# A change to a kernel

A Trainium2 kernel in Tile for eight cores. Each change is traced through the code before it is run; then its result is given, and at the end why.

## The inputs

From the reference program:

~~~python
D_MODEL = 2048
BATCH = 1
SEQ = 512
DEPTH = 1
NORM_EPS = 1e-6
N_BRANCH = 4
BRANCH_WIDTH = D_MODEL // 2
NUM_BUCKETS = 32
MAX_DISTANCE = 128
A_QK_DIM = 64
A_V_DIM = 2 * A_QK_DIM
A_HEADS = BRANCH_WIDTH // A_V_DIM
A_WIDTH = A_HEADS * A_V_DIM
Q_BLOCK = 128
B_HEAD_DIM = 64
B_HEADS = BRANCH_WIDTH // B_HEAD_DIM
B_KV_HEADS = B_HEADS // 4
B_WIDTH = B_HEADS * B_HEAD_DIM
WINDOW = 128
C_HEAD_DIM = 64
C_HEADS = BRANCH_WIDTH // C_HEAD_DIM
C_WIDTH = C_HEADS * C_HEAD_DIM
C_GROUPS = 2
C_STATE = 128
C_CONV = 4
CHUNK = 128
C_CONV_CH = C_WIDTH + 2 * C_GROUPS * C_STATE
D_WIDTH = BRANCH_WIDTH
D_CONV = 31
IN_SPLITS = (
    2 * A_HEADS * A_QK_DIM, 2 * A_HEADS * A_QK_DIM, A_WIDTH, A_WIDTH,
    B_WIDTH, B_KV_HEADS * B_HEAD_DIM, B_KV_HEADS * B_HEAD_DIM, B_WIDTH,
    C_CONV_CH, C_HEADS, C_WIDTH,
    2 * D_WIDTH, D_WIDTH,
    N_BRANCH * D_MODEL,
)
N_IN = sum(IN_SPLITS)
kernel_name = "hybrid_diffattn_swa_ssd_conformer"
_first_inputs = setup_float32
~~~

The reference program's inputs, by name, type and shape, before any split over the cores:

~~~text
x: bfloat16 [1, 512, 2048]
norm_w: bfloat16 [1, 2048]
w_in: bfloat16 [1, 2048, 20496]
diff_lambda: bfloat16 [1, 4, 64]
diff_subln_w: bfloat16 [1, 128]
swa_sinks: bfloat16 [1, 16]
ssd_conv_w: bfloat16 [1, 4, 1536]
ssd_conv_b: bfloat16 [1, 1536]
ssd_dt_bias: bfloat16 [1, 16]
ssd_a_log: bfloat16 [1, 16]
ssd_d: bfloat16 [1, 16]
ssd_norm_w: bfloat16 [1, 1024]
conf_conv_w: bfloat16 [1, 31, 1024]
conf_conv_b: bfloat16 [1, 1024]
conf_ln_w: bfloat16 [1, 1024]
conf_ln_b: bfloat16 [1, 1024]
w_branch: bfloat16 [1, 4, 1024, 2048]
w_out: bfloat16 [1, 2048, 2048]
rel_bias: bfloat16 [32, 24]
final_norm_w: bfloat16 [2048]
~~~

## The kernel

This version passes the check below.

~~~python
import math
import ml_dtypes
import numpy as np
import concourse.bass as bass
from concourse import mybir
from concourse.libnrt import ArmIdentity
from concourse.replica_groups import dma_engine_bitmask_d2d, get_dma_mask_from_physical
BF = mybir.dt.bfloat16
F32 = mybir.dt.float32
F16 = mybir.dt.float16
E = mybir.EngineType
ACT = mybir.ActivationFunctionType
OP = mybir.AluOpType
AX = mybir.AxisListType
NEG = -1.0e30
GROUPS = [list(range(8))]
ALL8 = ("core_a", "core_b", "hbm")
O_AQ, O_AK, O_AV, O_AG = 0, 1024, 2048, 3072
O_BQ, O_BK, O_BV, O_BG = 4096, 5120, 5376, 5632
O_CX, O_CB, O_CC, O_DT, O_CZ = 6656, 7680, 7936, 8192, 8208
O_DV, O_DGT, O_DG, O_MG = 9232, 10256, 11280, 12304
def input_shard_spec():
    return {
        "w_branch": (None, None, None, ALL8),
        "conf_conv_w": (None, None, ALL8),
        "conf_conv_b": (None, ALL8),
        "conf_ln_w": (None, ALL8),
        "conf_ln_b": (None, ALL8),
        "ssd_norm_w": (None, ALL8),
        "swa_sinks": (None, ALL8),
        "ssd_dt_bias": (None, ALL8),
        "ssd_a_log": (None, ALL8),
        "ssd_d": (None, ALL8),
    }
def _bucket(d):
    n = np.maximum(d, 0)
    nf = np.maximum(n, 1).astype(np.float32)
    large = 16 + (np.log(nf / np.float32(16)) / np.float32(math.log(8.0)) * np.float32(16)).astype(np.int32)
    large = np.minimum(large, 31)
    return np.where(n < 16, n, large)
def _onehot(dist, valid):
    m = np.zeros((33, dist.shape[0]), np.float32)
    b = _bucket(dist)
    for v in range(dist.shape[0]):
        m[b[v] if valid[v] else 32, v] = 1.0
    return m
def kernel(tc, ins, outs):
    nc = tc.nc
    bf = ml_dtypes.bfloat16
    ar = np.arange(128)
    eye = np.eye(128, dtype=np.float32)
    dA = 511 - np.arange(640)
    dB = 255 - np.arange(384)
    cb_np = np.concatenate([eye, eye[::-1], np.where(ar[None, :] < ar[:, None], NEG, 0.0), np.ones((128, 128))], axis=1)
    c_bf = nc.inline_tensor(cb_np.astype(bf), name="c_bf")
    c2_np = np.zeros((128, 1280), np.float32)
    c2_np[0:33, 0:1024] = np.concatenate([_onehot(dA, dA >= 0), _onehot(dB, (dB >= 0) & (dB < 128))], axis=1)
    c2_np[:, 1024:1152] = ar[:, None] <= ar[None, :]
    c2_np[:, 1152:1280] = ar[:, None] % 32 == ar[None, :] % 32
    c_2 = nc.inline_tensor(c2_np.astype(bf), name="c_2")
    selg = np.zeros((2, 8), np.float32)
    selg[0, :4] = 1.0
    selg[1, 4:] = 1.0
    c_sel = nc.inline_tensor(selg, name="c_sel")
    x, w_in = ins["x"], ins["w_in"]
    out = outs[0]
    pid = nc.sync.partition_id()
    gid = nc.gpsimd.partition_id()
    stt = nc.vector.scalar_tensor_tensor
    mm = nc.tensor.matmul
    from contextlib import ExitStack
    with ExitStack() as es:
        cst = es.enter_context(tc.sbuf_pool(name="cst", bufs=1))
        wp = es.enter_context(tc.sbuf_pool(name="wp", bufs=9))
        sb = es.enter_context(tc.sbuf_pool(name="sb", bufs=1))
        sb2 = es.enter_context(tc.sbuf_pool(name="sb2", bufs=2))
        pj = es.enter_context(tc.psum_pool(name="pj", bufs=2))
        pa = es.enter_context(tc.psum_pool(name="pa", bufs=1))
        px = es.enter_context(tc.psum_pool(name="px", bufs=4))
        dr = es.enter_context(tc.tile_pool(name="dr", bufs=1, space=bass.MemoryType.DRAM))
        xts = [sb.tile([128, 2048], BF, name="xt", tag="x4", bufs=4) for _ in range(4)]
        xv = x[0].rearrange("(t p) d -> p t d", p=128)
        for t in range(3):
            nc.sync.dma_start(out=xts[t][:], in_=xv[:, t, :])
        cbf = cst.tile([128, 512], BF, name="cbf")
        nc.scalar.dma_start(out=cbf[:], in_=c_bf[:, :])
        ident, jrev, mneg, ones_bf = cbf[:, 0:128], cbf[:, 128:256], cbf[:, 256:384], cbf[:, 384:512]
        nwr = cst.tile([16, 128], BF, name="nwr")
        nc.scalar.dma_start(out=nwr[:], in_=ins["norm_w"][0].rearrange("(k p) -> k p", p=128))
        wv = w_in[0].rearrange("(k p) n -> p k n", p=128)
        prow = cst.tile([46, 128], BF, name="prow")
        nc.gpsimd.memset(prow[:], 0.0)
        small = [(prow[0:31, :], ins["conf_conv_w"][0])]
        for off, r, n in ((pid * 64 + 1024, 1, 64), (pid * 128, 0, 128)):
            small.append((prow[34 + 4 * r:38 + 4 * r, 0:n], ins["ssd_conv_w"][0][:, bass.ds(off, n)]))
            small.append((prow[42 + r:43 + r, 0:n], ins["ssd_conv_b"][:, bass.ds(off, n)]))
        for r, nm in ((31, "conf_conv_b"), (32, "conf_ln_w"), (33, "conf_ln_b"), (44, "diff_subln_w"), (45, "ssd_norm_w")):
            small.append((prow[r:r + 1, :], ins[nm][:, :]))
        hs = cst.tile([128, 4, 2], BF, name="hs")
        for j, nm in ((1, "ssd_dt_bias"), (2, "ssd_a_log"), (0, "swa_sinks"), (3, "ssd_d")):
            small.append((hs[:, j, :], ins[nm][:, :].partition_broadcast(128)))
        tab = cst.tile([33, 3], BF, name="tab")
        small.append((tab[0:32, 0:1], ins["rel_bias"][:, bass.ds(pid, 1)]))
        small.append((tab[0:32, 1:3], ins["rel_bias"][:, bass.ds(pid * 2 + 8, 2)]))
        c2 = cst.tile([128, 1280], BF, name="c2")
        small.append((c2[:], c_2[:, :]))
        lamr = cst.tile([128, 4, 64], BF, name="lamr")
        small.append((lamr[:], ins["diff_lambda"][0].partition_broadcast(128)))
        sel = cst.tile([128, 8], F32, name="sel")
        small.append((sel[:], c_sel[bass.ds(pid // 4, 1), :].partition_broadcast(128)))
        def load(o, i, n=8, slip=True):
            step = o.shape[1] // n
            for h in range(n):
                nc.sync.dma_start(out=o[:, step * h:step * h + step], in_=i[:, step * h:step * h + step])
                if small and slip:
                    a, b = small.pop(0)
                    nc.sync.dma_start(out=a, in_=b)
        def load_w(col):
            w = wp.tile([128, 16, 128], BF, name="w", tag="w")
            load(w, wv[:, :, bass.ds(col, 128)], 4 if small else 8)
            return w
        def load_mg(b):
            if b < 2:
                w = wp.tile([128, 16, 256], BF, name="wq", tag="wq", bufs=2)
            else:
                w = cst.tile([128, 16, 256], BF, name="wq", tag="yall%d" % (b - 2))
            load(w, wv[:, :, bass.ds(pid * 256 + (O_MG + b * 2048), 256)], 4 if b == 0 else 8, b > 0)
            return w
        wMG = [load_mg(0)]
        nc.sync.dma_start(out=xts[3][:], in_=xv[:, 3, :])
        wCM = wp.tile([128, 16, 128], BF, name="w", tag="w")
        load(wCM[:, :, 0:64], wv[:, :, bass.ds(pid * 64 + O_CB, 64)], 2)
        load(wCM[:, :, 64:128], wv[:, :, bass.ds(pid * 64 + O_BK, 64)], 2)
        wDV, wDG = load_w(pid * 128 + O_DV), load_w(pid * 128 + O_DGT)
        wCX = load_w(pid * 128 + O_CX)
        wtm = wp.tile([128, 16, 130], BF, name="wtm", bufs=1)
        nc.sync.dma_start(out=wtm[:, :, 0:2], in_=wv[:, :, bass.ds(pid * 2 + O_DT, 2)])
        load(wtm[:, :, 2:130], wv[:, :, bass.ds(pid * 128 + O_AV, 128)])
        wAQ, wAK = load_w(pid * 128 + O_AQ), load_w(pid * 128 + O_AK)
        wCZ, wDg, wAG = load_w(pid * 128 + O_CZ), load_w(pid * 128 + O_DG), load_w(pid * 128 + O_AG)
        wBQ, wBG = load_w(pid * 128 + O_BQ), load_w(pid * 128 + O_BG)
        wMG += [load_mg(1), load_mg(2), load_mg(3)]
        wb = []
        for b in range(4):
            w = wp.tile([128, 8, 256], BF, name="wb", tag="w")
            load(w, ins["w_branch"][0, b].rearrange("(k p) d -> p k d", p=128), 4)
            wb.append(w)
        wo = {}
        wov = ins["w_out"][0]
        nhalf = cst.tile([128, 1], F32, name="nhalf")
        nc.gpsimd.memset(nhalf[:], -0.5)
        one = cst.tile([128, 1], F32, name="one")
        nc.gpsimd.memset(one[:], 1.0)
        nw = cst.tile([128, 16], F32, name="nw")
        hT = [cst.tile([128, 8, 512], BF, name="hT%d" % i) for i in range(2)]
        gts = [cst.tile([128, 4, 512], F16, name="gts%d" % d) for d in range(2)]
        pg = [pj.tile([128, 512], F32, name="ps", tag="ps") for _ in range(2)]
        SP = 1792
        sst = [cst.tile([128, 4], F32, name="ss%d" % t) for t in range(4)]
        xns = []
        def sums(t):
            scr = sb2.tile([128, SP], BF, name="scr", bufs=1)
            scv = sb2.tile([128, 2048 - SP], BF, name="scv", bufs=1)
            nc.scalar.activation(scr[:], xts[t][:, 0:SP], ACT.Square, accum_out=sst[t][:, 0:1])
            stt(scv[:], xts[t][:, SP:2048], 1.0, xts[t][:, SP:2048], OP.mult, OP.mult, accum_out=sst[t][:, 1:2])
        def rstd(t):
            ss = sst[t]
            stt(ss[:, 2:3], ss[:, 0:1], 2048e-6, ss[:, 1:2], OP.add, OP.add)
            nc.gpsimd.tensor_tensor(ss[:, 3:4], ss[:, 2:3], nhalf[:], OP.pow)
        def norm(t):
            xn = sb2.tile([128, 2048], BF, name="xn", tag="xn")
            nc.vector.tensor_scalar(xn[:], xts[t][:], sst[t][:, 3:4], math.sqrt(2048.0), OP.mult, OP.mult)
            xns.append(xn)
        def flip(t, mid=lambda: None):
            ts = slice(t * 128, t * 128 + 128)
            for k0, n in ((0, 8), (8, 4), (12, 4)):
                if k0 == 8:
                    mid()
                pt = px.tile([128, 8, 128], BF, name="pt", tag="x")
                for k in range(n):
                    nc.tensor.transpose(pt[:, k, :], xns[t][:, (k0 + k) * 128:(k0 + k) * 128 + 128], ident)
                if k0 == 8:
                    for k in range(n):
                        nc.scalar.activation(hT[1][:, k, ts], pt[:, k, :], ACT.Copy, scale=nw[:, k0 + k:k0 + k + 1])
                else:
                    nc.vector.tensor_tensor(hT[k0 // 8][:, k0 % 8:k0 % 8 + n, ts], pt[:, 0:n, :], nw[:, k0:k0 + n].unsqueeze(2).to_broadcast([128, n, 128]), OP.mult)
        def mg0(t):
            for d in range(2):
                for k in range(16):
                    mm(pg[d][:, t * 128:t * 128 + 128], lhsT=wMG[0][:, k, d * 128:d * 128 + 128], rhs=hT[k // 8][:, k % 8, t * 128:t * 128 + 128],
                       start=(k == 0), stop=(k == 15))
        with tc.manual_schedule(engines={E.PE, E.DVE, E.Activation, E.Pool}):
            warm = cst.tile([128, 512], BF, name="warm", tag="yall3")
            nc.vector.memset(warm[:], 0.0)
            pw = px.tile([128, 512], F32, name="pw", tag="x")
            def keep_warm(n):
                for _ in range(n):
                    mm(pw[:], lhsT=warm[:, 0:128], rhs=warm[:], start=True, stop=True)
            keep_warm(11)
            sums(0)
            pn = px.tile([128, 16], BF, name="pn", tag="x")
            nc.tensor.transpose(pn[:], nwr[:], ident[0:16, 0:16])
            rstd(0)
            nc.vector.tensor_copy(nw[:], pn[:])
            keep_warm(5)
            sums(1)
            norm(0)
            rstd(1)
            sums(2)
            norm(1)
            flip(0, lambda: rstd(2))
            norm(2)
            keep_warm(3)
            flip(1)
            mg0(0)
            sums(3)
            flip(2, lambda: rstd(3))
            mg0(1)
            norm(3)
            mg0(2)
            flip(3)
            mg0(3)
        for d in range(2):
            nc.scalar.activation(gts[d][:, 0, :], pg[d][:], ACT.Tanh, scale=0.5)
        ohc = c2[0:33, 0:1024]
        nc.gpsimd.memset(tab[32:33, :], NEG)
        utri = cst.tile([128, 128], F32, name="utri")
        p2 = cst.tile([128, 128], F32, name="p2")
        ones_f = cst.tile([128, 128], F32, name="ones_f")
        nc.gpsimd.memset(ones_f[:], 1.0)
        pp = px.tile([128, 46], BF, name="pp", tag="x")
        nc.tensor.transpose(pp[:], prow[:], ident[0:46, 0:46])
        par = cst.tile([128, 46], F32, name="par")
        nc.vector.tensor_copy(par[:], pp[:])
        parh = cst.tile([128, 46], F32, name="parh")
        nc.vector.tensor_scalar(parh[:], par[:], 0.5, None, OP.mult)
        wA = cst.tile([128, 1], F32, name="wA")
        nc.vector.tensor_scalar(wA[:], par[:, 44:45], 0.5 * 0.8, None, OP.mult)
        hsf = cst.tile([128, 4, 2], F32, name="hsf")
        nsink = cst.tile([128, 2], F32, name="nsink")
        dskf = cst.tile([128, 1], F32, name="dskf")
        aneg = cst.tile([128, 2], F32, name="aneg")
        nlam = cst.tile([128, 1], F32, name="nlam")
        TA = cst.tile([128, 512], BF, name="TA")
        TB = cst.tile([128, 2, 256], BF, name="TB")
        def small2():
            nc.vector.tensor_copy(hsf[:], hs[:])
            nc.vector.tensor_scalar(nsink[:], hsf[:, 0, :], -1.0, None, OP.mult)
            for h in range(2):
                nc.vector.tensor_copy(dskf[64 * h:64 * h + 64, :], hsf[64 * h:64 * h + 64, 3, h:h + 1])
            nc.vector.tensor_copy(utri[:], c2[:, 1024:1152])
            nc.vector.tensor_copy(p2[:], c2[:, 1152:1280])
            nc.scalar.activation(aneg[:], hsf[:, 2, :], ACT.Exp)
            lp = cst.tile([128, 2, 64], F32, name="lp")
            lv = lamr[:].rearrange("p (a b) d -> p a b d", b=2)
            nc.vector.tensor_tensor(lp[:], lv[:, :, 0, :], lv[:, :, 1, :], OP.mult)
            ls = cst.tile([128, 2], F32, name="ls")
            nc.vector.tensor_reduce(ls[:], lp[:], axis=AX.X, op=OP.add)
            le = cst.tile([128, 2], F32, name="le")
            nc.scalar.activation(le[:], ls[:], ACT.Exp)
            stt(nlam[:], le[:, 1:2], -0.2, le[:, 0:1], OP.add, OP.subtract)
            gv = dr.tile([3, 1024], BF, name="gv")
            gsb = sb2.tile([3, 1024], BF, name="gsb", tag="xn")
            for j in range(2):
                pb = px.tile([3, 512], F32, name="pb", tag="x")
                mm(pb[:], lhsT=tab[:], rhs=ohc[:, j * 512:j * 512 + 512], start=True, stop=True)
                nc.scalar.copy(gsb[:, j * 512:j * 512 + 512], pb[:])
            nc.gpsimd.dma_start(out=gv[:], in_=gsb[:])
            def overlap(row, col, n):
                a = gv[row:row + 1, col:col + n]
                return bass.AP(a.tensor, a.offset, [[1, 128], [1, n]])
            nc.gpsimd.dma_start(out=TA[:], in_=overlap(0, 0, 512))
            for h in range(2):
                nc.gpsimd.dma_start(out=TB[:, h, :], in_=overlap(1 + h, 640, 256))
        done = set()
        bg = []
        def drain(n):
            for _ in range(min(n, len(bg))):
                bg.pop(0)()
        def ptile(name, w, evac):
            ps = pj.tile([128, 512], F32, name="ps", tag="ps")
            for k in range(16):
                mm(ps[:], lhsT=w[:, k, :], rhs=hT[k // 8][:, k % 8, :], start=(k == 0), stop=(k == 15))
                if k in (3, 7, 11):
                    drain(1)
                    yield
            evac(ps)
            done.add(name)
            drain(1)
            yield
        def run(g):
            for _ in g:
                pass
        def silu2(dst):
            def f(ps):
                t = sb2.tile([128, 512], F16, name="th", tag="th")
                nc.scalar.activation(t[:], ps[:], ACT.Tanh, scale=0.5)
                stt(dst[:], t[:], 1.0, ps[:], OP.add, OP.mult)
            return f
        def conv4(ps, P, wc, bcol, dst):
            pd = sb2.tile([128, 515], BF, name="pd", tag="pd")
            nc.gpsimd.memset(pd[:, 0:3], 0.0)
            nc.scalar.copy(pd[0:P, 3:515], ps[0:P, :])
            u = [sb2.tile([128, 512], F32, name="cu%d" % i, tag="f2", bufs=6) for i in range(2)]
            nc.vector.tensor_scalar(u[0][0:P], pd[0:P, 0:512], parh[0:P, wc:wc + 1], parh[0:P, bcol:bcol + 1], OP.mult, OP.add)
            for q in range(1, 4):
                stt(u[q % 2][0:P], pd[0:P, q:q + 512], parh[0:P, wc + q:wc + q + 1], u[(q + 1) % 2][0:P], OP.mult, OP.add)
            t = sb2.tile([128, 512], F16, name="th", tag="th")
            nc.scalar.activation(t[0:P], u[1][0:P], ACT.Tanh)
            stt(dst[0:P, :], t[0:P], 1.0, u[1][0:P], OP.add, OP.mult)
        cml = sb.tile([128, 512], BF, name="cml")
        cg = cst.tile([128, 8, 512], BF, name="cg", tag="yall3")
        bckv = sb.tile([128, 4, 512], BF, name="bckv", tag="x4", bufs=4)
        cBC, kvT = bckv[:, 0:2, :], bckv[:, 2:4, :]
        def allgather(dst, src):
            with tc.collective(replica_groups=GROUPS, shared_outs=[dst], sems=1) as cc:
                inc = cc.remote_dma_broadcast_einops(dst, src, remote_sem=cc.sems[0], repeat="R p f -> S p R f")
                cc.wait_inc(cc.sems[0], inc, acquire=[dst])
        def evCM(ps):
            nc.scalar.copy(cml[64:128, :], ps[64:128, :])
            conv4(ps, 64, 38, 43, cml)
            allgather(cg[:], cml[:])
            cgv = cg[:].rearrange("p (j r) f -> p j r f", j=2)
            for s in range(2):
                nc.gpsimd.dma_start(out=cBC[64 * s:64 * s + 64, :, :], in_=cgv[0:64, :, bass.ds(gid // 4 * 2 + s, 1), :].rearrange("p j r f -> p j (r f)"))
                nc.gpsimd.dma_start(out=kvT[64 * s:64 * s + 64, :, :], in_=cgv[64:128, :, bass.ds(gid // 2, 1), :].rearrange("p j r f -> p j (r f)"))
        cx = sb.tile([128, 512], BF, name="cx")
        run(ptile("CM", wCM, evCM))
        dv = sb.tile([128, 512], BF, name="dv")
        hp = sb.tile([128, 30 + 512], BF, name="hp")
        dac2 = sb.tile([128, 2, 512], F32, name="dacc", tag="x4", bufs=4)
        dacc = [dac2[:, i, :] for i in range(2)]
        dc = dacc[0]
        def evDG(ps):
            tg = sb2.tile([128, 512], F16, name="th", tag="th")
            nc.scalar.activation(tg[:], ps[:], ACT.Tanh, scale=0.5)
            nc.gpsimd.memset(hp[:, 0:30], 0.0)
            stt(hp[:, 30:542], tg[:], 1.0, dv[:], OP.add, OP.mult)
            bg.append(lambda: nc.vector.tensor_scalar(dacc[0], hp[:, 0:512], parh[:, 0:1], par[:, 31:32], OP.mult, OP.add))
            for j in range(1, 31):
                bg.append(lambda j=j: stt(dacc[j % 2], hp[:, j:j + 512], parh[:, j:j + 1], dacc[(j + 1) % 2], OP.mult, OP.add))
        run(ptile("DV", wDV, lambda ps: nc.scalar.copy(dv[:], ps[:])))
        run(ptile("DG", wDG, evDG))
        run(ptile("CX", wCX, lambda ps: conv4(ps, 128, 34, 42, cx)))
        small2()
        vA = sb.tile([128, 4, 128], BF, name="vA")
        vB = sb.tile([128, 4, 64], BF, name="vB")
        dtr = sb.tile([128, 4, 2], F32, name="dtr")
        for t in range(4):
            ps = pj.tile([128, 512], F32, name="ps", tag="ps")
            for k in range(16):
                mm(ps[:, 0:130], lhsT=hT[k // 8][:, k % 8, t * 128:t * 128 + 128], rhs=wtm[:, k, :], start=(k == 0), stop=(k == 15))
            nc.vector.tensor_tensor(dtr[:, t, :], ps[:, 0:2], hsf[:, 1, :], OP.add)
            nc.scalar.copy(vA[:, t, :], ps[:, 2:130])
            drain(1)
        dta = sb.tile([128, 4, 2], F32, name="dta")
        nc.vector.tensor_scalar(dta[:], dtr[:], -1.0, None, OP.mult)
        nc.vector.tensor_tensor(dta[:], dta[:], dtr[:], OP.min)
        nc.scalar.activation(dta[:], dta[:], ACT.Exp)
        nc.scalar.activation(dta[:], dta[:], ACT.Ln, bias=one[:, 0:1])
        dtt = sb.tile([128, 4, 2], F32, name="dtt")
        stt(dtt[:], dtr[:], 0.0, dta[:], OP.max, OP.add)
        da = sb.tile([128, 4, 2], F32, name="da")
        stt(da[:], dtt[:], -1.0, aneg[:].unsqueeze(1).to_broadcast([128, 4, 2]), OP.mult, OP.mult)
        s2z = sb.tile([128, 512], BF, name="s2z")
        s2a = sb.tile([128, 512], BF, name="s2a")
        s2b = sb.tile([128, 512], BF, name="s2b")
        s2d = sb.tile([128, 512], BF, name="s2d")
        yall = [cst.tile([128, 8, 512], BF, name="yall%d" % b) for b in range(3)]
        stat = sb.tile([128, 3, 4], F32, name="stat")
        statr = sb.tile([128, 8, 12], F32, name="statr")
        def colsum(js):
            p = px.tile([128, 3, 4], F32, name="cs", tag="x")
            for j, src in js:
                for t in range(4):
                    mm(p[:, j, t:t + 1], lhsT=src[:, t * 128:t * 128 + 128], rhs=ones_bf[:, 0:1], start=True, stop=True)
            lo, hi = js[0][0], js[-1][0] + 1
            nc.vector.tensor_copy(stat[:, lo:hi, :], p[:, lo:hi, :])
        ygs = sb.tile([128, 1024], F32, name="ygs", tag="x4", bufs=4)
        yg, sts = ygs[:, 0:512], ygs[:, 512:896].rearrange("p (c n) -> p c n", c=3)
        cB, cC = cBC[:, 0, :], cBC[:, 1, :]
        def mixC():
            pc = px.tile([128, 2, 8], F32, name="pc", tag="x")
            dav = da[:].rearrange("p c h -> p (c h)")
            mm(pc[:, 0, :], lhsT=utri, rhs=dav, start=True, stop=True)
            mm(pc[:, 1, :], lhsT=ones_f, rhs=dav, start=True, stop=True)
            acum = sb.tile([128, 4, 2], F32, name="acum")
            nc.vector.tensor_copy(acum[:].rearrange("p c h -> p (c h)"), pc[:, 0, :])
            dst = sb.tile([128, 4, 2], F32, name="dst")
            nc.vector.tensor_tensor(dst[:].rearrange("p c h -> p (c h)"), pc[:, 1, :], acum[:].rearrange("p c h -> p (c h)"), OP.subtract)
            nc.scalar.activation(dst[:], dst[:], ACT.Exp)
            px1 = px.tile([128, 4, 128], BF, name="px1", tag="x")
            for c in range(4):
                nc.tensor.transpose(px1[:, c, :], cx[:, c * 128:c * 128 + 128], ident)
            xdt = sb.tile([128, 4, 2, 64], BF, name="xdt")
            nc.vector.tensor_tensor(xdt[:].rearrange("p c h q -> p (c h) q"), px1[:].rearrange("p c (h q) -> p (c h) q", h=2),
                                    dtt[:].rearrange("p c h -> p (c h)").unsqueeze(2).to_broadcast([128, 8, 64]), OP.mult)
            xds = sb.tile([128, 4, 2, 64], BF, name="xds")
            nc.vector.tensor_tensor(xds[:].rearrange("p c h q -> p (c h) q"), xdt[:].rearrange("p c h q -> p (c h) q"),
                                    dst[:].rearrange("p c h -> p (c h)").unsqueeze(2).to_broadcast([128, 8, 64]), OP.mult)
            yield
            ea, mt, cme = [], [], []
            ea2 = sb.tile([128, 2, 512], F32, name="ea2", tag="x4", bufs=4)
            decs = []
            for h in range(2):
                pbc = px.tile([128, 4, 128], F32, name="pbc", tag="x")
                for c in range(4):
                    mm(pbc[:, c, :], lhsT=da[:, c, h:h + 1].to_broadcast([128, 128]), rhs=utri, start=True, stop=True)
                e = ea2[:, h, :]
                nc.scalar.activation(e, pbc[:].rearrange("p c l -> p (c l)"), ACT.Exp)
                ea.append(e)
                arg = sb2.tile([128, 4, 128], F32, name="arg", tag="f2", bufs=6)
                nc.vector.tensor_tensor(arg[:], pbc[:], acum[:, :, h:h + 1].to_broadcast([128, 4, 128]), OP.subtract)
                nc.gpsimd.tensor_tensor(arg[:], arg[:], mneg.unsqueeze(1).to_broadcast([128, 4, 128]), OP.add)
                dec = sb2.tile([128, 512], F32, name="dec", tag="f2", bufs=6)
                nc.scalar.activation(dec[:], arg[:].rearrange("p c l -> p (c l)"), ACT.Exp)
                decs.append(dec)
                yield
            pbt = px.tile([128, 4, 128], BF, name="pbt", tag="x")
            for c in range(3):
                nc.tensor.transpose(pbt[:, c, :], cB[:, c * 128:c * 128 + 128], ident)
            bT = sb.tile([128, 3, 128], BF, name="bT")
            nc.scalar.copy(bT[:], pbt[:, 0:3, :])
            pcb = px.tile([128, 512], F32, name="pcb", tag="x")
            for c in range(4):
                mm(pcb[:, c * 128:c * 128 + 128], lhsT=cB[:, c * 128:c * 128 + 128], rhs=cC[:, c * 128:c * 128 + 128], start=True, stop=True)
            for h in range(2):
                m = sb.tile([128, 512], BF, name="mt%d" % h)
                nc.vector.tensor_tensor(m[:], decs[h][:], pcb[:], OP.mult)
                mt.append(m)
                ce = sb.tile([128, 512], BF, name="cme%d" % h)
                nc.gpsimd.tensor_tensor(ce[:], ea[h], cC, OP.mult)
                cme.append(ce)
            yield
            pst = px.tile([128, 3, 128], F32, name="pst", tag="x")
            for c in range(3):
                mm(pst[:, c, :], lhsT=bT[:, c, :], rhs=xds[:, c].rearrange("p h q -> p (h q)"), start=True, stop=True)
            nc.scalar.copy(sts, pst[:])
            prev = sb.tile([128, 2, 128], F32, name="prev")
            prevb = sb.tile([128, 3, 128], BF, name="prevb")
            nc.scalar.copy(prevb[:, 0, :], sts[:, 0, :])
            for c in (1, 2):
                for h in range(2):
                    src = sts[:, 0, 64 * h:64 * h + 64] if c == 1 else prev[:, 0, 64 * h:64 * h + 64]
                    stt(prev[:, c - 1, 64 * h:64 * h + 64], src, ea[h][:, c * 128 + 127:c * 128 + 128], sts[:, c, 64 * h:64 * h + 64], OP.mult, OP.add)
                nc.scalar.copy(prevb[:, c, :], prev[:, c - 1, :])
            while "CZ" not in done:
                yield
            yield
            py = px.tile([128, 512], F32, name="py", tag="x")
            for c in range(4):
                for h in range(2):
                    o = py[64 * h:64 * h + 64, c * 128:c * 128 + 128]
                    mm(o, lhsT=xdt[:, c, h, :], rhs=mt[h][:, c * 128:c * 128 + 128], start=True, stop=(c == 0))
                    if c:
                        mm(o, lhsT=prevb[:, c - 1, 64 * h:64 * h + 64], rhs=cme[h][:, c * 128:c * 128 + 128], start=False, stop=True)
            yc0 = sb2.tile([128, 512], F32, name="yc0", tag="f2", bufs=6)
            stt(yc0[:], cx[:], dskf[:, 0:1], py[:], OP.mult, OP.add)
            stt(yg, yc0[:], 0.5, s2z[:], OP.mult, OP.mult)
            sq = sb2.tile([128, 512], BF, name="sq", tag="pd")
            nc.scalar.activation(sq[:], yg, ACT.Square)
            yield
            colsum([(0, sq)])
            while bg:
                yield
            dcb = sb.tile([128, 512], BF, name="dcb", tag="xds")
            nc.scalar.copy(dcb[:], dc)
            dsq = sb2.tile([128, 512], BF, name="sq", tag="pd")
            nc.scalar.activation(dsq[:], dc, ACT.Square)
            yield
            colsum([(1, dcb), (2, dsq)])
            with tc.collective(replica_groups=GROUPS, shared_outs=[statr[:]], sems=1) as cc:
                inc = cc.remote_dma_broadcast_einops(statr[:], stat[:].rearrange("p a f -> p (a f)"), remote_sem=cc.sems[0], repeat="R p f -> S p R f")
                cc.wait_inc(cc.sems[0], inc, acquire=[statr[:]])
            rsum = sb.tile([128, 3, 4], F32, name="rsum")
            tmpc = sb.tile([128, 8, 4], F32, name="tmpc")
            nc.vector.tensor_tensor(tmpc[:], statr[:, :, 0:4], sel[:].unsqueeze(2).to_broadcast([128, 8, 4]), OP.mult)
            nc.vector.tensor_reduce(rsum[:, 0, :], tmpc[:].rearrange("p r c -> p c r"), axis=AX.X, op=OP.add)
            nc.vector.tensor_reduce(rsum[:, 1:3, :].rearrange("p a c -> p (a c)"), statr[:, :, 4:12].rearrange("p r c -> p c r"), axis=AX.X, op=OP.add)
            mv = sb.tile([128, 4, 4], F32, name="mv")
            nc.vector.tensor_scalar(mv[:, 0, :], rsum[:, 0, :], 1.0 / 512, 1e-6, OP.mult, OP.add)
            nc.vector.tensor_scalar(mv[:, 2, :], rsum[:, 1, :], 1.0 / 1024, None, OP.mult)
            stt(mv[:, 3, :], mv[:, 2, :], -1.0, mv[:, 2, :], OP.mult, OP.mult)
            stt(mv[:, 1, :], rsum[:, 2, :], 1.0 / 1024, mv[:, 3, :], OP.mult, OP.add)
            nc.vector.tensor_scalar(mv[:, 1, :], mv[:, 1, :], 0.0, 1e-6, OP.max, OP.add)
            rv = sb.tile([128, 3, 4], F32, name="rv")
            nc.gpsimd.tensor_tensor(rv[:, 0:2, :], mv[:, 0:2, :], nhalf[:].unsqueeze(2).to_broadcast([128, 2, 4]), OP.pow)
            nc.vector.tensor_tensor(rv[:, 2, :], mv[:, 2, :], rv[:, 1, :], OP.mult)
            rvh = sb.tile([128, 2, 3, 4], BF, name="rvh")
            nc.vector.tensor_copy(rvh[:, 0], rv[:])
            nc.vector.tensor_tensor(rvh[:, 1], rv[:], rvh[:, 0], OP.subtract)
            yield
            def rowb(j):
                p = px.tile([128, 512], F32, name="gs", tag="x")
                for t in range(4):
                    for i in range(2):
                        mm(p[:, t * 128:t * 128 + 128], lhsT=rvh[:, i, j, t:t + 1].to_broadcast([128, 128]), rhs=ident, start=(i == 0), stop=(i == 1))
                return p
            pC = rowb(0)
            yc = sb2.tile([128, 512], BF, name="yc", tag="pd")
            stt(yc[:], yg, par[:, 45:46], pC[:], OP.mult, OP.mult)
            allgather(yall[2][:], yc[:])
            pD, pM = rowb(1), rowb(2)
            xd = sb2.tile([128, 512], F32, name="xd", tag="f2", bufs=6)
            nc.vector.tensor_tensor(xd[:], dc, pD[:], OP.mult)
            nc.vector.tensor_tensor(xd[:], xd[:], pM[:], OP.subtract)
            nc.vector.tensor_scalar(xd[:], xd[:], parh[:, 32:33], parh[:, 33:34], OP.mult, OP.add)
            td = sb2.tile([128, 512], F16, name="th", tag="th")
            nc.scalar.activation(td[:], xd[:], ACT.Tanh)
            sd = sb2.tile([128, 512], F32, name="sd", tag="f2", bufs=6)
            stt(sd[:], td[:], 1.0, xd[:], OP.add, OP.mult)
            while "Dg" not in done:
                yield
            yd = sb2.tile([128, 512], BF, name="yd", tag="pd")
            stt(yd[:], sd[:], 0.5, s2d[:], OP.mult, OP.mult)
            allgather(y3[:], yd[:])
        y3 = cst.tile([128, 8, 512], BF, name="y3", tag="yall3")
        yall.append(y3)
        qT = sb.tile([128, 512], BF, name="qT", tag="q")
        kT = sb.tile([128, 512], BF, name="kT", tag="k")
        ya = sb.tile([128, 512], BF, name="ya", tag="dv")
        def mixA():
            while not {"AQ", "AK"} <= done:
                yield
            for i in (3, 2, 1, 0):
                n = 128 * (i + 1)
                qs = slice(128 * i, 128 * i + 128)
                ps = pa.tile([128, 2, 512], F32, name="sc", tag="sc")
                for m in range(2):
                    mm(ps[:, m, 0:n], lhsT=qT[64 * m:64 * m + 64, qs], rhs=kT[64 * m:64 * m + 64, 0:n], start=True, stop=False)
                for m in range(2):
                    mm(ps[:, m, 0:n], lhsT=jrev, rhs=TA[:, 384 - 128 * i:512], start=False, stop=True)
                ngm = sb2.tile([128, 2], F32, name="ngm")
                nc.vector.tensor_reduce(ngm[:], ps[:, :, 0:n], axis=AX.X, op=OP.max, negate=True)
                P = sb2.tile([128, 2, 512], BF, name="P", tag="xn")
                sm = sb2.tile([128, 2], F32, name="sm")
                for m in range(2):
                    nc.scalar.activation(P[:, m, 0:n], ps[:, m, 0:n], ACT.Exp, bias=ngm[:, m:m + 1], accum_out=sm[:, m:m + 1])
                yield
                rr = sb2.tile([128, 2], F32, name="rr")
                nc.vector.reciprocal(rr[:], sm[:])
                nc.vector.tensor_tensor(rr[:, 1:2], rr[:, 1:2], nlam[:], OP.mult)
                a0 = sb2.tile([128, 512], BF, name="a0")
                nc.vector.tensor_scalar(a0[:, 0:n], P[:, 0, 0:n], rr[:, 0:1], None, OP.mult)
                aa = sb2.tile([128, 512], BF, name="aa")
                stt(aa[:, 0:n], P[:, 1, 0:n], rr[:, 1:2], a0[:, 0:n], OP.mult, OP.add)
                yield
                pat = px.tile([128, 4, 128], BF, name="pat", tag="x")
                for kt in range(i + 1):
                    nc.tensor.transpose(pat[:, kt, :], aa[:, kt * 128:kt * 128 + 128], ident)
                aT = sb2.tile([128, 4, 128], BF, name="aT", tag="aT")
                nc.scalar.copy(aT[:, 0:i + 1, :], pat[:, 0:i + 1, :])
                yield
                po = px.tile([128, 128], F32, name="po", tag="x")
                for kt in range(i + 1):
                    mm(po[:], lhsT=aT[:, kt, :], rhs=vA[:, kt, :], start=(kt == 0), stop=(kt == i))
                so = sb2.tile([128, 128], F32, name="so")
                s1 = sb2.tile([128, 2], F32, name="s1")
                nc.scalar.activation(so[:], po[:], ACT.Square, accum_out=s1[:, 0:1])
                nc.vector.tensor_scalar(s1[:, 1:2], s1[:, 0:1], 1.0 / 128, 1e-6, OP.mult, OP.add)
                rs = sb2.tile([128, 1], F32, name="rs")
                nc.gpsimd.tensor_tensor(rs[:], s1[:, 1:2], nhalf[:, 0:1], OP.pow)
                yo = sb2.tile([128, 128], BF, name="yo")
                nc.vector.tensor_scalar(yo[:], po[:], rs[:, 0:1], None, OP.mult)
                yield
                while "AG" not in done:
                    yield
                pyt = px.tile([128, 128], BF, name="pyt", tag="x")
                nc.tensor.transpose(pyt[:], yo[:], ident)
                stt(ya[:, qs], pyt[:], wA[:, 0:1], s2a[:, qs], OP.mult, OP.mult)
            allgather(yall[0][:], ya[:])
            done.add("A")
        qB = sb.tile([128, 512], BF, name="qB")
        yb = sb.tile([128, 512], BF, name="yb", tag="cml")
        kB = kvT[:, 0, :]
        def mixB():
            while "BQ" not in done:
                yield
            pv = px.tile([128, 4, 64], BF, name="pv", tag="x")
            for t in range(4):
                nc.tensor.transpose(pv[:, t, :], kvT[0:64, 1, t * 128:t * 128 + 128], ident[0:64, 0:64])
            nc.scalar.copy(vB[:], pv[:])
            for i in range(4):
                qs = slice(128 * i, 128 * i + 128)
                lo = max(0, i - 1) * 128
                n = 128 * (i + 1) - lo
                nb = n // 128
                ps = pa.tile([128, 2, 512], F32, name="scb", tag="sc")
                for h in range(2):
                    mm(ps[:, h, 0:n], lhsT=qB[64 * h:64 * h + 64, qs], rhs=kB[64 * h:64 * h + 64, lo:lo + n], start=True, stop=False)
                for h in range(2):
                    mm(ps[:, h, 0:n], lhsT=jrev, rhs=TB[:, h, 256 - n:256], start=False, stop=True)
                ngm = sb2.tile([128, 2], F32, name="ngmb")
                nc.vector.tensor_reduce(ngm[:], ps[:, :, 0:n], axis=AX.X, op=OP.max, negate=True)
                nc.vector.tensor_tensor(ngm[:], ngm[:], nsink[:], OP.min)
                P = sb2.tile([128, 2, 256], BF, name="PB", tag="PB")
                sm = sb2.tile([128, 2], F32, name="smb")
                for h in range(2):
                    nc.scalar.activation(P[:, h, 0:n], ps[:, h, 0:n], ACT.Exp, bias=ngm[:, h:h + 1], accum_out=sm[:, h:h + 1])
                sk = sb2.tile([128, 2], F32, name="sk")
                nc.vector.tensor_tensor(sk[:], ngm[:], nsink[:], OP.subtract)
                nc.scalar.activation(sk[:], sk[:], ACT.Exp)
                yield
                nc.vector.tensor_tensor(sm[:], sm[:], sk[:], OP.add)
                rr = sb2.tile([128, 2], F32, name="rrb")
                nc.vector.reciprocal(rr[:], sm[:])
                for h in range(2):
                    nc.vector.tensor_scalar(P[:, h, 0:n], P[:, h, 0:n], rr[:, h:h + 1], None, OP.mult)
                yield
                pbt2 = px.tile([128, 4, 128], BF, name="pbt2", tag="x")
                for h in range(2):
                    for kt in range(nb):
                        nc.tensor.transpose(pbt2[:, h * nb + kt, :], P[:, h, kt * 128:kt * 128 + 128], ident)
                pT = sb2.tile([128, 4, 128], BF, name="pT", tag="pT")
                nc.scalar.copy(pT[:, 0:2 * nb, :], pbt2[:, 0:2 * nb, :])
                yield
                while "BG" not in done:
                    yield
                pyb = px.tile([128, 128], F32, name="pyb", tag="x")
                for h in range(2):
                    for kt in range(nb):
                        mm(pyb[64 * h:64 * h + 64, :], lhsT=vB[:, lo // 128 + kt, :], rhs=pT[:, h * nb + kt, :], start=(kt == 0), stop=(kt == nb - 1))
                stt(yb[:, qs], pyb[:], 0.5, s2b[:, qs], OP.mult, OP.mult)
            allgather(yall[1][:], yb[:])
            done.add("B")
        def mg(b, d):
            return ptile("MG%d%d" % (b, d), wMG[b][:, :, d * 128:d * 128 + 128],
                         lambda ps: nc.scalar.activation(gts[d][:, b, :], ps[:], ACT.Tanh, scale=0.5))
        fill = [
            ptile("AQ", wAQ, lambda ps: nc.scalar.mul(qT[:], ps[:], 0.125)),
            ptile("AK", wAK, lambda ps: nc.scalar.copy(kT[:], ps[:])),
            ptile("CZ", wCZ, silu2(s2z)),
            ptile("Dg", wDg, silu2(s2d)),
            ptile("AG", wAG, silu2(s2a)),
            ptile("BQ", wBQ, lambda ps: nc.scalar.mul(qB[:], ps[:], 0.125)),
            ptile("BG", wBG, silu2(s2b)),
            mg(1, 0), mg(1, 1),
            mg(2, 0), mg(2, 1), mg(3, 0), mg(3, 1),
        ]
        mix = [mixC(), mixA(), mixB()]
        i = 0
        while fill or mix:
            for g in list(mix):
                try:
                    next(g)
                except StopIteration:
                    mix.remove(g)
            while fill:
                try:
                    next(fill[0])
                    break
                except StopIteration:
                    fill.pop(0)
            if not fill:
                drain(4)
        def load_wo(ks, pool, tag, **kw):
            w = pool.tile([128, len(ks), 2048], BF, name="wo", tag=tag, **kw)
            for j, k in enumerate(ks):
                r0 = (k % 8) * 256 + (k // 8) * 128
                load(w[:, j, :], wov[r0:r0 + 128, :], 4)
                wo[k] = w[:, j, :]
        for k in range(5):
            load_wo([k], wp, "w")
        for k in (5, 7):
            load_wo([k, k + 1], wp, "wq", bufs=2)
        for k in range(9, 13):
            load_wo([k], sb, "x4", bufs=4)
        load_wo([13, 14], cst, "hT0")
        load_wo([15], cst, "hT1")
        fnw = sb2.tile([128, 512], BF, name="fnw", tag="pT")
        xres = [sb2.tile([128, 512], BF, name="xres", tag="PB") for _ in range(2)]
        for q in range(4):
            qs, qc = slice(32 * q, 32 * q + 32), slice(512 * q, 512 * q + 512)
            nc.sync.dma_start(out=fnw[qs, :], in_=ins["final_norm_w"][qc].unsqueeze(0).partition_broadcast(32))
            for h in range(2):
                nc.sync.dma_start(out=xres[h][qs, :], in_=x[0][bass.ds(pid * 32 + h * 256, 32), qc])
        mr = [[sb.tile([128, 8, 32], BF, name="mr%d%d" % (h, d)) for d in range(2)] for h in range(2)]
        for h in range(2):
            hs2 = slice(256 * h, 256 * h + 256)
            acc = [sb2.tile([128, 256], F32, name="uacc%d" % d, tag="f2", bufs=6) for d in range(2)]
            for b, d in ((2, 0), (2, 1), (3, 0), (3, 1), (0, 0), (1, 0), (0, 1), (1, 1)):
                ps = pj.tile([128, 512], F32, name="ps", tag="ps")
                for k in range(8):
                    mm(ps[:, 0:256], lhsT=wb[b][:, k, d * 128:d * 128 + 128], rhs=yall[b][:, k, hs2], start=(k == 0), stop=(k == 7))
                if b == 2:
                    stt(acc[d][:], gts[d][:, b, hs2], 1.0, ps[:, 0:256], OP.add, OP.mult)
                    continue
                u = sb2.tile([128, 256], F32, name="u", tag="f2", bufs=6)
                stt(u[:], gts[d][:, b, hs2], 1.0, ps[:, 0:256], OP.add, OP.mult)
                if b != 1:
                    nc.vector.tensor_tensor(acc[d][:], acc[d][:], u[:], OP.add)
                    continue
                mgd = sb.tile([128, 256], BF, name="mg%d%d" % (h, d))
                nc.vector.tensor_tensor(mgd[:], acc[d][:], u[:], OP.add)
                with tc.collective(replica_groups=GROUPS, shared_outs=[mr[h][d][:]], sems=1) as cc:
                    inc = cc.remote_dma_broadcast_einops(mr[h][d][:], mgd[:].rearrange("p (s f) -> p s f", s=8), remote_sem=cc.sems[0], rearrange="R p S f -> S p R f")
                    cc.wait_inc(cc.sems[0], inc, acquire=[mr[h][d][:]])
        po2 = [px.tile([128, 512], F32, name="po2", tag="x") for _ in range(2)]
        falls = [cst.tile([128, 8, 512], BF, name="fall%d" % h, tag="yall%d" % (h + 2)) for h in range(2)]
        fins = []
        def oproj(h, ks):
            for k in ks:
                for q in range(4):
                    mm(po2[h][32 * q:32 * q + 32, :], lhsT=mr[h][k // 8][:, k % 8, :], rhs=wo[k][:, 512 * q:512 * q + 512],
                       start=(k == 0), stop=(k == 15))
        def final(h):
            sr = sb2.tile([128, 1], F32, name="sr")
            res = sb2.tile([128, 512], F32, name="res", tag="f2", bufs=6)
            stt(res[:], po2[h][:], 0.5, xres[h][:], OP.mult, OP.add)
            rsq = sb2.tile([128, 512], BF, name="rsq", tag="xn")
            nc.scalar.activation(rsq[:], res[:], ACT.Square, accum_out=sr[:])
            rfw = sb2.tile([128, 512], F32, name="rfw", tag="f2", bufs=6)
            nc.vector.tensor_tensor(rfw[:], res[:], fnw[:], OP.mult)
            yield
            pf = px.tile([128, 1], F32, name="pf", tag="x")
            mm(pf[:], lhsT=p2[:], rhs=sr[:], start=True, stop=True)
            sf = sb2.tile([128, 2], F32, name="sf")
            nc.vector.tensor_scalar(sf[:, 0:1], pf[:], 1.0 / 2048, 1e-6, OP.mult, OP.add)
            nc.gpsimd.tensor_tensor(sf[:, 1:2], sf[:, 0:1], nhalf[:, 0:1], OP.pow)
            fin = sb2.tile([128, 512], BF, name="fin", tag="aT")
            nc.vector.tensor_scalar(fin[:], rfw[:], sf[:, 1:2], None, OP.mult)
            fins.append(fin)
            yield
        place = {}
        for k in range(128):
            a = ArmIdentity(k, n=128)
            place[a.logical] = a.pa
        oproj(0, range(16))
        f0, f1 = final(0), final(1)
        next(f0)
        oproj(1, range(8))
        next(f0)
        oproj(1, range(8, 16))
        next(f1)
        with tc.collective(replica_groups=GROUPS, shared_outs=[f[:] for f in falls], sems=2) as cc:
            for h in range(2):
                if h:
                    next(f1)
                for arm in tc.SwitchCoreId([E.Pool], n=128):
                    me = arm.logical % 8
                    dst = place[arm.logical - me]
                    masks = [get_dma_mask_from_physical(place[arm.logical - me + r].phys, dst.phys) for r in range(8)]
                    cc.remote_dma(falls[h][:, me, :], fins[h][:], remote_sem=cc.sems[h], pid=dst.pnc, routing_id=dst.rid, dma_engine_mask=masks[me])
                    if me == 0:
                        cc.wait_inc(cc.sems[h], sum(m.bit_count() for m in masks), acquire=[falls[h][:]])
        ov = out[0].rearrange("(h r t) (q f) -> h q t r f", h=2, t=32, q=4)
        with tc.If(pid == 0):
            for h in range(2):
                for q in range(4):
                    nc.sync.dma_start(out=ov[h, q], in_=falls[h][32 * q:32 * q + 32, :, :])
~~~

## The check

Each version is built for the chip and then run in the instruction-level simulator with its race detector on. The run must end, and the outputs must be finite and agree with the reference within bounds. A version can fail by a data race, a semaphore race, a deadlock, NaN or inf, wrong values, a read of memory that it has not written, or a refusal by the build. The simulator fills memory that was never written with NaN and refuses most reads of bytes that still belong to an earlier tile. Tile gives a tile its slot at its first write; tiles of one tag take their slots in the order in which the code first writes them, while other ready work may be reordered; a deadlock over slots is found when the kernel is built. The race detector takes semaphore waits and drains, with what follows from them, as order. Queue order serves between TensorE's matmuls and transposes, except in the row-tile case below; on another engine it does not order a compute instruction's write after an earlier compute instruction's read, whatever the distance. It also counts as data races, when nothing orders them, two engines on one PSUM bank and 32-partition quadrant, reads included; two matmuls from different row tiles of one tiling mode into one bank and quadrant; and two Pool instructions in which different Q7 cores both read or both write the same 16 partitions, the cores being counted from each operand's start partition. A wait on an engine's compute instruction covers its earlier compute instructions. Most reads of SBUF or PSUM bytes last written under another tensor's name are refused, padding included.

## Change 1, to the kernel above

~~~diff
--- before.py
+++ after.py
@@ -585,11 +585,10 @@
                 lo = max(0, i - 1) * 128
                 n = 128 * (i + 1) - lo
                 nb = n // 128
-                ps = pa.tile([128, 2, 512], F32, name="scb", tag="sc")
+                ps = px.tile([128, 2, 256], F32, name="scb", tag="x")
                 for h in range(2):
-                    mm(ps[:, h, 0:n], lhsT=qB[64 * h:64 * h + 64, qs], rhs=kB[64 * h:64 * h + 64, lo:lo + n], start=True, stop=False)
-                for h in range(2):
-                    mm(ps[:, h, 0:n], lhsT=jrev, rhs=TB[:, h, 256 - n:256], start=False, stop=True)
+                    mm(ps[:, h, 0:n], lhsT=jrev, rhs=TB[:, h, 256 - n:256], start=True, stop=False)
+                    mm(ps[:, h, 0:n], lhsT=qB[64 * h:64 * h + 64, qs], rhs=kB[64 * h:64 * h + 64, lo:lo + n], start=False, stop=True)
                 ngm = sb2.tile([128, 2], F32, name="ngmb")
                 nc.vector.tensor_reduce(ngm[:], ps[:, :, 0:n], axis=AX.X, op=OP.max, negate=True)
                 nc.vector.tensor_tensor(ngm[:], ngm[:], nsink[:], OP.min)
~~~

### Trace

1. Single hunk, in `mixB`. `ps` moves from `pa` (`[128, 2, 512]` F32, tag `sc`, bufs 1) to `px` (`[128, 2, 256]` F32, tag `x`, bufs 4). The two matmul loops merge: per head, the bias matmul `jrev` x `TB` comes first with `start=True`, then q·k with `start=False, stop=True`. No semaphore call, SBUF tile or collective changes.

2. PSUM space. The old tile was 2 x 512 x 4 = 4096 bytes, two banks. The new one is 2 x 256 x 4 = 2048 bytes, exactly one bank. The pools stay at pj 2 + pa 2 (still needed by `mixA`) + px 4 = 8 banks. It fits.

3. Shapes. At i=0: lo=0, n=128, and the columns written are 0:128 and 256:384. At i=1: lo=0, n=256. At i=2: lo=128, n=256. At i=3: lo=256, n=256, and both halves are full. `TB[:, h, 256 - n:256]` has n columns and `kB[..., lo:lo + n]` has n, ending at 512 for i=3. Reads are `ps[:, :, 0:n]` and `ps[:, h, 0:n]`, only written columns, so the i=0 gaps 128:256 and 384:512 are never read.

4. Do the two heads' `start=True` flags damage each other, now that they share a bank? The Trainium skill's PSUM page says that `first_mm` clears the written bits of the whole 2 KiB bank over the written quadrants, leaving the data. Order: `jrev` h=0 clears and writes 0:n; q·k h=0 finds the bits set and adds, closing that group; `jrev` h=1 clears all bits and writes 256:256+n; q·k h=1 adds there. Nothing adds to head 0 after the second clear. The old order of loops in one bank would have overwritten head 0's scores; the merged loop does not.

5. Arithmetic. Bias plus score equals score plus bias up to fp32 rounding. Masked entries start near -1e30 and a score cannot move them visibly, as before. Exp gives 0 there.

6. Row tiles. q·k h=0 contracts partitions 0-63, h=1 contracts 64-127; both are K=64, M=128, writing all four quadrants of what is now one bank. Can they run together? Formerly they were adjacent but in different banks. Now the issue order is jrev0 (rows 0-127), qk0 (0-63), jrev1 (0-127), qk1 (64-127). The pair qk0, qk1 is of one tiling mode, the kind that the check names, and no semaphore lies between them.

7. What stands between them is jrev1, which needs every row, including those of qk0 and those of qk1. It is of the full-array mode, so neither neighbour is a different row tile of its mode; queue order serves qk0 before jrev1 and jrev1 before qk1. The tensor-engine page adds that MATMULs start and end in program order. Can the scheduler drop jrev1 from between? All four write one bank of one tile, and same-bank TensorE accesses keep queue order, so the sequence should hold. What remains open is whether the detector accepts order through the full-array matmul or compares the pair alone; the printed lines do not settle this.

8. Other engines on the bank. `tensor_reduce` on VectorE reads after qk1. The Exps on ScalarE take `bias=ngm`, which comes from that reduce through the `OP.min`; hence the two readers are serial, and PE has finished first. The next tenant waits for the tile's release.

9. Slots of tag `x`. Each trip adds one tile, read by reduce and two Exps, all written before the next `yield`. Could a reader depend on a later `x` tile? Exp writes `P`, tag `PB`, two slots: trip 2 needs trip 0's `P` freed by the transposes into trip 0's `pbt2`, written earlier in the code. `mixC` holds at most `pC`, `pD`, `pM` within one step, whose readers need no later `x` tile. In trip 0 `pv` precedes and is freed by `nc.scalar.copy(vB[:], pv[:])`. No cycle.

10. Tag `sc` now serves `mixA` alone: its four tiles i=3..0 follow one another, and losing the `scb` tenants removes waits only for shared slots.

11. Weighing. Space, flags, reads and slots close. The riskiest access is qk1 into the bank that qk0 wrote; the interposed `lhsT=jrev` matmul with `start=True` orders them. A pass is forecast by a modest margin, with a PSUM data race on that pair as the alternative.

Verdict before the run: it passes the check (chance of passing: 60 in 100).

### Result

The version failed with a data race.

~~~text
concourse.bass_interp.WorkerRaceCondition: Worker process crashed during simulation: 1 (exit code 1), 2 (exit code 1), 3 (exit code 1), 4 (exit code 1), 5 (exit code 1), 6 (exit code 1), 7 (exit code 1), 8 (exit code 1)
Worker 1 raised bass_rust.PsumBankConflict: PSUM bank conflict (core 0): PE WRITE(scb_1296) and the earlier PE WRITE(scb_1296) both use PSUM bank 5, partitions 0-31, and nothing orders them: the earlier instruction is PE instruction #1276 and engine PE is only synchronized with PE instructions through #1242. PSUM collision: two Tensor Engine matmuls from different row tiles (stationary operands at SBUF partitions 0 and 64, tiling mode 64x128) write the same PSUM bank quadrant (partitions 0-127 and 0-127) without ordering. The PE array runs different row tiles of one tiling mode concurrently; o [cut]
Prior Instruction I-1298 :  PE Matmult out=[dt.float32@scb_1296_set:[[512, 128], [1, 128]]] in=[dt.bfloat16@bckv_631_set+1024:[[2048, 64], [1, 128]], dt.bfloat16@qB_880_set:[[512, 64], [1, 128]]] start_tensor_calc=False stop_tensor_calc=True tile_size=(64, 128) tile_position=(0, 0) ldweights=False  update:S[PE_88]+=4 layer=timed_kernel
Current Instruction I-1300 :  PE Matmult wait:S[DMASW7_88]>=16 out=[dt.float32@scb_1296_set+256:[[512, 128], [1, 128]]] in=[dt.bfloat16@bckv_631_set+132096:[[2048, 64], [1, 128]], dt.bfloat16@qB_880_set+32768:[[512, 64], [1, 128]]] start_tensor_calc=False stop_tensor_calc=True tile_size=(64, 128) tile_position=(64, 0) ldweights=False  update:S[PE_88]++1 layer=timed_kernel
Prior Instruction Traceback:
File "kernel.py", line 644, in kernel
next(g)
File "kernel.py", line 591, in mixB
mm(ps[:, h, 0:n], lhsT=qB[64 * h:64 * h + 64, qs], rhs=kB[64 * h:64 * h + 64, lo:lo + n], start=False, stop=True)
~~~

## Trying a fix

Step 6 names the pair: I-1298 (`tile_position=(0, 0)`) and I-1300 (`(64, 0)`), both in bank 5; step 7's open question is answered, since PE is synchronized only through #1242, not #1276. Each row tile needs its own `px` bank; one shared bank would need a semaphore wait.

~~~diff
--- before.py
+++ after.py
@@ -586,15 +586,16 @@
                 n = 128 * (i + 1) - lo
                 nb = n // 128
-                ps = px.tile([128, 2, 256], F32, name="scb", tag="x")
+                ps = [px.tile([128, 256], F32, name="scb%d" % h, tag="x") for h in range(2)]
                 for h in range(2):
-                    mm(ps[:, h, 0:n], lhsT=jrev, rhs=TB[:, h, 256 - n:256], start=True, stop=False)
-                    mm(ps[:, h, 0:n], lhsT=qB[64 * h:64 * h + 64, qs], rhs=kB[64 * h:64 * h + 64, lo:lo + n], start=False, stop=True)
+                    mm(ps[h][:, 0:n], lhsT=jrev, rhs=TB[:, h, 256 - n:256], start=True, stop=False)
+                    mm(ps[h][:, 0:n], lhsT=qB[64 * h:64 * h + 64, qs], rhs=kB[64 * h:64 * h + 64, lo:lo + n], start=False, stop=True)
                 ngm = sb2.tile([128, 2], F32, name="ngmb")
-                nc.vector.tensor_reduce(ngm[:], ps[:, :, 0:n], axis=AX.X, op=OP.max, negate=True)
+                for h in range(2):
+                    nc.vector.tensor_reduce(ngm[:, h:h + 1], ps[h][:, 0:n], axis=AX.X, op=OP.max, negate=True)
                 nc.vector.tensor_tensor(ngm[:], ngm[:], nsink[:], OP.min)
                 P = sb2.tile([128, 2, 256], BF, name="PB", tag="PB")
                 sm = sb2.tile([128, 2], F32, name="smb")
                 for h in range(2):
-                    nc.scalar.activation(P[:, h, 0:n], ps[:, h, 0:n], ACT.Exp, bias=ngm[:, h:h + 1], accum_out=sm[:, h:h + 1])
+                    nc.scalar.activation(P[:, h, 0:n], ps[h][:, 0:n], ACT.Exp, bias=ngm[:, h:h + 1], accum_out=sm[:, h:h + 1])
                 sk = sb2.tile([128, 2], F32, name="sk")
                 nc.vector.tensor_tensor(sk[:], ngm[:], nsink[:], OP.subtract)
~~~

Two live tiles of tag `x` hold different banks, so the two q·k row tiles no longer meet; a later tenant waits for the reduce and the Exp that read the bank. PSUM stays at 2 + 2 + 4 = 8 banks. The new risk is slots: a trip takes two of four, but their readers need no later `x` tile. Both reductions fill `ngm` before `OP.min`. A pass is likely; an untried schedule is the remaining doubt. Chance of passing: 90 in 100.

The patched version passed the check.

The run confirms that separate banks for the two heads clear the race and that two `x` tiles a trip cause no deadlock; the patched version was not run on a chip. The patch cures the fault. It gives up the single bank a trip: two of the four `x` slots are held. "One shared bank would need a semaphore wait" is too narrow: the check takes a drain as order too.

## Why change 1 failed

The deciding rule stands in the check and the message: queue order does not serve across row tiles of one mode in one bank and quadrant, and the `jrev` matmul issued between them is no wait. In the passing kernel `[128, 2, 512]` gave each head its own bank.

The Trainium skill's PSUM page says that the hardware does not arbitrate a bank collision, that keeping row tiles apart in one bank is left to software, and that the collision between row tiles was measured. Whether a full-array matmul between them keeps them apart on silicon is not settled: not run.

The trace in hindsight. Step 6 found the exact pair. Step 7 then let it go: "queue order serves qk0 before jrev1 and jrev1 before qk1". That chained two queue orders into an order between qk0 and qk1. The one wait printed with the pair, I-1300's on `S[DMASW7_88]`, is for a DMA and not for I-1298 or any later PE instruction. Step 7 also leaned on matmuls starting and ending in program order, but the tensor-engine page that it cites also describes row-tile matmuls overlapping in flight, so ordered ends do not keep two apart in one bank.

Step 7 admitted the question was open; step 11 counted it closed with "the interposed `lhsT=jrev` matmul with `start=True` orders them". Slicing `qB[64 * h:64 * h + 64, qs]` at starts 0 and 64 against a 2048-byte tile showed the fault. The bank clearing of step 4 and the counts of steps 2 and 3 hold.

To carry over. When matmuls from different row tiles of one tiling mode, here with stationary operands at partitions 0 and 64, come to write one PSUM bank and quadrant, look for a semaphore wait or a drain that orders them; a full-array matmul issued in between does not order the pair for the detector.
